# A change to a kernel

A Trainium2 kernel in raw Bass. Each change is traced through the code before it is run; then its result is given, and at the end why.

## The inputs

From the reference program:

~~~python
D_MODEL = 1024
BATCH = 1
SEQ = 1024
DEPTH = 1
D_MIX = D_MODEL
D_A = D_MIX // 2
D_B = D_MIX - D_A
CHUNK = 128
H_A = 4
HD_A = D_A // H_A
H_B = 4
HD_B = D_B // H_B
CONV_W = 31
D_FF = 4 * D_MODEL
IN_COLS = 2 * D_A + 2 * D_B
EPS = 1e-6
DEPTH_2 = 2
N_A_LAYERS = DEPTH_2 // 2
N_B_LAYERS = DEPTH_2 - N_A_LAYERS
QB = 128
DA_HEAD_DIM = 64
DA_HEADS = D_MODEL // (2 * DA_HEAD_DIM)
DA_QK = DA_HEADS * 2 * DA_HEAD_DIM
DA_V = DA_HEADS * 2 * DA_HEAD_DIM
DA_IN = 2 * DA_QK + DA_V + DA_V
LAMBDA_INIT = tuple(0.8 - 0.6 * math.exp(-0.3 * l) for l in range(N_A_LAYERS))
SB_HEAD_DIM = 64
SB_HEADS = D_MODEL // SB_HEAD_DIM
SB_W = SB_HEADS * SB_HEAD_DIM
SB_IN = SB_W + SB_W
ROPE_THETA = 500000.0
ROT_DIM = DA_HEAD_DIM // 4
RMS_EPS = 1e-6
_drawn_inputs = setup_inputs
def setup_inputs(seed=0):
    out = dict(first_inputs(seed))
    for name, value in second_inputs(seed + 1).items():
        if name != "x":
            out[name + "_2"] = value
    return out
def setup_inputs(seed=0):
    import zlib
    import numpy as np
    out = dict(_drawn_inputs(seed))
    spreads = {}
    factors = {'sgu_ln_g': 3.856,
     'sgu_ln_b': 8.0,
     'conv_ln_b': 4.939,
     'a_norm_2': 4.021,
     'a_q_norm_2': 8.0,
     'a_k_norm_2': 8.0,
     'a_lq1_2': 7.542,
     'a_lk1_2': 5.4,
     'a_lk2_2': 4.772,
     'a_subln_2': 6.245,
     'kv_norm_2': 7.005,
     'b_norm_2': 7.102}
    for name, (base, spread) in spreads.items():
        noise = np.random.default_rng([zlib.crc32(name.encode()), seed]).standard_normal(out[name].shape)
        drawn = base * np.exp(spread * noise) if base else spread * noise
        out[name] = __import__('jax').numpy.asarray(drawn.astype(out[name].dtype))
    for name, factor in factors.items():
        out[name] = (out[name] * factor).astype(out[name].dtype)
    return out
~~~

## The kernel

This version passes the check below. Parts that the changes do not touch are left out, as marked.

~~~python
import math
from contextlib import ExitStack
import concourse.bass as bass
from concourse import mybir
F32 = mybir.dt.float32
F16 = mybir.dt.float16
BF16 = mybir.dt.bfloat16
I32 = mybir.dt.int32
ALU = mybir.AluOpType
ACT = mybir.ActivationFunctionType
AX = mybir.AxisListType
P = 128
S = 1024
D = 1024
NT = S // P
EPS = 1e-6
# ... lines 17 to 31 left out
    def up(self, *key, by=1):
        self.n += by
        self.value[key] = self.n
        return self.sem, by
    def at(self, *key):
        return self.sem, self.value.get(key, 1)
    def last(self):
        return self.sem, self.n
class Nothing:
    def then_inc(self, sem, by):
        return self
# ... lines 43 to 45 left out
    def wait_ge(self, sem, value):
        if sem and self.passed.get(sem.name, 0) < value:
            self.passed[sem.name] = value
            if self.engine:
                self.engine.wait_ge(sem, value)
    def matmul(self, *a, **k):
        return self.engine.matmul(*a, **k) if self.engine else Nothing()
    def transpose(self, *a):
        return self.engine.transpose(*a) if self.engine else Nothing()
    def dma_start(self, *a):
        return self.engine.dma_start(*a) if self.engine else Nothing()
    def activation(self, *a, **k):
        return self.engine.activation(*a, **k) if self.engine else Nothing()
    def copy(self, *a):
        return self.engine.copy(*a) if self.engine else Nothing()
    def memset(self, *a):
        return self.engine.memset(*a) if self.engine else Nothing()
    def tensor_copy(self, *a):
        return self.engine.tensor_copy(*a) if self.engine else Nothing()
    def tensor_tensor(self, *a):
        return self.engine.tensor_tensor(*a) if self.engine else Nothing()
    def tensor_scalar(self, *a):
        return self.engine.tensor_scalar(*a) if self.engine else Nothing()
    def scalar_tensor_tensor(self, out, in0, scalar, in1, op0, op1):
        if not self.engine:
            return Nothing()
        return self.engine.scalar_tensor_tensor(out=out, in0=in0, scalar=scalar, in1=in1, op0=op0, op1=op1)
# ... lines 73 to 76 left out
    def tensor_reduce(self, *a, **k):
        return self.engine.tensor_reduce(*a, **k) if self.engine else Nothing()
    def reciprocal(self, *a):
        return self.engine.reciprocal(*a) if self.engine else Nothing()
# ... lines 81 to 89 left out
        self.turn, self.place, self.held, self.before, self.emptied = 0, {}, {}, {}, {}
    def again(self):
        self.turn, self.held = 0, {}
    def take(self, key, among=range(8)):
        i = among[self.turn % len(among)]
        self.turn += 1
        return self.take_at(key, i)
    def take_at(self, key, i):
        self.place[key], self.before[key] = i, self.held.get(i)
        self.held[i] = key
        return self.aps[i]
    def ap(self, key):
        return self.aps[self.place.get(key, 0)]
    def empty(self, keys, signal, *mark):
        up = signal.up(*mark)
        for key in keys:
            self.emptied[key] = signal.last()
        return up
    def free(self, key):
        return self.emptied.get(self.before[key], (None, 0))
# ... lines 110 to 130 left out
def block_kernel(nc, A):
    ctx = ExitStack()
    with ctx:
        def sb(name, shape, dt=F32):
            return ctx.enter_context(nc.sbuf_tensor(name, shape, dt))
        signals = {}
        def sig(name):
            if name not in signals:
                signals[name] = Signal(ctx.enter_context(nc.semaphore("s_" + name)))
            return signals[name]
        R0 = sb("R0", [P, 8192])
        R1 = sb("R1", [P, 8192])
        R2 = sb("R2", [P, 8192])
        R3 = sb("R3", [P, 4096 + 4 * (S + PAD)])
        RG = sb("RG", [P, 16384])
        WS = RG[:, 8192:16384]
        ident = sb("ident", [P, P])
        ones = sb("ones", [P, P])
        OV = sb("OV", [P, 2304])
# ... lines 150 to 155 left out
        sqb = OV[:, 1024:1536]
# ... lines 157 to 159 left out
        identb = sb("identb", [P, P], BF16)
        maskb = sb("maskb", [P, P], BF16)
        cols = sb("cols", [P, 60])
        PB = sb("PB", [P, 256])
        qg, kg, subln = PB[:, 0:64], PB[:, 64:128], PB[:, 128:256]
        lamt = sb("lamt", [P, 8])
# ... lines 166 to 173 stand in the diff
        orr = sb("orr", [P, 16])
        epst = sb("epst", [P, 1])
        PS = ctx.enter_context(nc.psum_tensor("PS", [P, 4096], F32))
        banks = Banks(PS)
# ... lines 178 to 184 stand in the diff
        def w_col(i, j):
            return col(72 + 3 * (i % 4) + j)
        def w_inv(i):
            return col(48 + i % 3)
        def w_scale(i, j=0):
            return col(51 + 2 * (i % 3) + j)
# ... lines 191 to 207 left out
        def view_kt(R):
            return R[:, 0:8192].rearrange("p (k n) -> p k n", k=8)
        def tokens4(a):
            return a.rearrange("p (t q) -> p t q", t=4)
        HT = R0[:, :].bitcast(F16).rearrange("p (t s k q) -> p t s k q", t=8, s=2, k=8)
# ... lines 213 to 224 left out
        def cols512(n):
            return slice(512 * n, 512 * n + 512)
# ... lines 227 to 239 left out
        V = R3[:, 0:4096].rearrange("p (t d) -> p t d", t=8)
# ... lines 241 to 248 left out
        FH = [R3[:, 4096 * i:4096 * i + 4096].bitcast(F16).rearrange("p (s k n) -> p s k n", s=2, k=4)
              for i in range(2)]
        pairs = cols[:, 0:16].rearrange("p (k o) -> p k o", k=8)
# ... lines 252 to 263 stand in the diff
        V2 = R2[:, :].bitcast(F16).rearrange("p (s t d) -> p s t d", s=2, t=8)
        Q2 = R3[:, 0:8192].bitcast(F16).rearrange("p (s k n) -> p s k n", s=2, k=8)
        EB = [WS[:, 1024 * i:1024 * i + 1024] for i in range(3)]
        EC = [WS[:, 3072 + 1025 * i:3072 + 1025 * i + 1025] for i in range(4)]
# ... lines 268 to 270 left out
        XB3 = view_kt(R1)
        OUT = [R3[:, 1024 * i:1024 * i + 1024] for i in range(8)]
        half_first = [(mi, n) for n in range(2) for mi in range(4)]
# ... lines 274 to 280 stand in the diff
        def down_order(c, n):
# ... lines 282 to 284 left out
        def tensor(e):
            full = sig("bank_full")
            def product_t(i, m, n, rhs, key):
                b = banks.take(key)
                e.wait_ge(*sig("weight").at(i))
                e.wait_ge(*banks.free(key))
                last = 3 if w_wide(i) else 7
                for k in range(last + 1):
                    for ws, hs in ((0, 0), (0, 1), (1, 0)):
                        mm = e.matmul(b, w_half(i, ws)[:, k, 128 * m:128 * m + 128], rhs(k, n, hs),
                                      start=(k == 0 and ws + hs == 0), stop=(k == last and ws == 1))
                mm.then_inc(*full.up(*key))
                last_product[i] = key
            def product_n(i, t, key):
# ... lines 299 to 301 left out
                for k in range(8):
                    for hs, ws in ((0, 0), (0, 1), (1, 0)):
                        mm = e.matmul(b, h_lhs(k, t, hs), w_half(i, ws)[:, k, :],
# ... lines 305 to 310 left out
            def sums(name, n, sq):
# ... lines 312 to 314 left out
                for t in range(4):
                    for k in range(2):
                        mm = e.matmul(b[:, t:t + 1], sq[:, k, 128 * t:128 * t + 128], ones[:, 0:1],
# ... lines 318 to 456 left out
            def qk_turn(u):
# ... lines 458 to 460 left out
                for h in range(4):
                    mm = e.transpose(b[:, 128 * h:128 * h + 128], qkb[:, u % 2, 128 * h:128 * h + 128], ident[:, :])
# ... lines 463 to 482 left out
            def turn(name, i, u, src16):
                both = i < 4
                if both:
                    b = [banks.take_at((name, u, 0), 4 + u % 2).bitcast(F16)]
                    b = [b[0][:, 0:512], b[0][:, 512:1024]]
                    e.wait_ge(*banks.free((name, u, 0)))
                else:
                    b = [banks.take_at((name, u, s), 4 + s).bitcast(F16) for s in range(2)]
                    e.wait_ge(*banks.free((name, u, 0)))
                    e.wait_ge(*banks.free((name, u, 1)))
                for s in range(2):
# ... lines 494 to 555 stand in the diff
                        spread("kv_norm_2", 0)
                    e.wait_ge(*sig("bank_dve").at("ot", 4 * n + 3, 1))
# ... lines 558 to 580 left out
            def gate_turn(i, among):
                for g in range(2):
# ... lines 583 to 585 left out
                    for k in range(4):
                        at = 512 * g + 128 * k
                        mm = e.transpose(b[:, 128 * k:128 * k + 128], GG[:, i, at:at + 128], ident[:, :])
# ... lines 589 to 639 left out
        def vector(e):
# ... lines 641 to 645 left out
            def power(inv, f, top, bits=14):
                e.tensor_scalar(inv, top, TINY, 2.0 ** -bits, ALU.max, ALU.mult).then_inc(*step.up())
                e.wait_ge(*step.last())
                e.tensor_scalar(inv.bitcast(I32), inv.bitcast(I32), EXPONENT, None,
                                ALU.bitwise_and).then_inc(*step.up())
                e.wait_ge(*step.last())
                return e.reciprocal(f, inv)
            def low_half(high, low, src, f):
                return e.scalar_tensor_tensor(low, src, f, high, ALU.mult, ALU.subtract)
# ... lines 655 to 667 left out
                e.tensor_tensor(w_scale(i, j), w_inv(i), inv, ALU.mult).then_inc(*sig("w_scale").up(i, j))
            def h_scale(i, norm):
                at = NORM[norm]
                scale(i, HINV[:, at:at + 1])
# ... lines 672 to 717 left out
            def bank_low(key, dst):
                e.wait_ge(*sig("bank_high").at(*key))
                e.scalar_tensor_tensor(dst, banks.ap(key), 2.0 ** -20, bank_high(key), ALU.mult,
                                       ALU.subtract).then_inc(*banks.empty([key], sig("bank_dve"), *key))
# ... lines 722 to 764 left out
            e.tensor_tensor_reduce(LB0[:, 256:320], LB0[:, 256:320], LB0[:, 320:384], 1.0, 0.0, ALU.mult, ALU.add,
                                   lamt[:, 1:2]).then_inc(*sig("lambda_sums").up())
            e.wait_ge(*sig("lambda_exp").at())
            e.tensor_scalar(lamt[:, 4:5], lamt[:, 3:4], -LAM0, None, ALU.add).then_inc(*step.up())
# ... lines 769 to 784 stand in the diff
                power(col(6 + j), col(118 + j), col(116 + j), 10).then_inc(*step.up())
                e.wait_ge(*step.last())
                e.tensor_scalar(g, g, col(118 + j), None, ALU.mult).then_inc(*sig("qk_gains").up(j))
            e.tensor_tensor(ssc, scl[:, 6:7], scl[:, 7:8], ALU.mult).then_inc(*sig("constants").up("ssc"))
# ... lines 789 to 796 left out
            def conv_first(m):
                e.wait_ge(*sig("glu").at(m, 1))
                e.tensor_scalar(MIX[:, 4 + m, :], G[:, m, 0:S], tap(0, m), gain("conv_b", m), ALU.mult,
                                ALU.add).then_inc(*sig("conv_dve").up(m, 0))
# ... lines 801 to 1023 left out
            def qk_low(u):
                key = ("qt", u)
                e.wait_ge(*sig("qk_high").at(u))
                e.tensor_tensor(qk_dst(u, 1), banks.ap(key).rearrange("p (h q) -> p h q", h=4), qk_dst(u, 0),
                                ALU.subtract).then_inc(*banks.empty([key], sig("bank_dve"), *key))
# ... lines 1029 to 1038 left out
            for c in range(2):
                for t in range(NT):
# ... lines 1041 to 1052 stand in the diff
                    h_scale(29, "a_norm_2")
            measure(30)
            convert(30)
            def turned_pair(name, i, u, dst16, out):
                b = banks.ap((name, u, 0)).bitcast(F16).rearrange("p (s j q) -> p s j q", s=2, j=4)[:, :, 0:i + 1, :]
                e.wait_ge(*full.at(name, u, 1))
                e.tensor_copy(dst16[:, :, 0:i + 1, :], b).then_inc(*banks.empty([(name, u, 0)], out, u))
            def turned_half(name, i, u, s, dst16, out):
                b = banks.ap((name, u, s)).bitcast(F16).rearrange("p (j q) -> p j q", j=8)[:, 0:i + 1, :]
                e.wait_ge(*full.at(name, u, s))
                e.tensor_copy(dst16[:, s, 0:i + 1, :], b).then_inc(*banks.empty([(name, u, s)], out, *((u,) if s else (u, 0))))
            def finish_tile(i):
# ... lines 1065 to 1068 left out
                e.tensor_tensor(o3, o3, r3, ALU.mult).then_inc(*step.up())
                e.wait_ge(*sig("gg_gain").at(i))
# ... lines 1071 to 1076 stand in the diff
                e.wait_ge(*(sig("o_gated_pool").at(i) if i < 4 or i == 7 else sig("o_gated_dve").at(i)))
                e.tensor_reduce(col(18 + i % 4), OO[:, 1024 * i:1024 * i + 1024], AX.X, ALU.max,
                                apply_absolute_value=True).then_inc(*step.up())
            def finish_end(bt4):
                e.wait_ge(*step.last())
# ... lines 1082 to 1143 stand in the diff
            for i in (4, 5, 6):
                finish_tile(i)
            for i in (7, 4, 5, 6):
                finish_top(i)
            finish_end(1)
# ... lines 1149 to 1155 stand in the diff
                        diagonal(("final_g", 1), ("kv_norm_2", 0), 0)
                        normalize("kv_norm_2", 0, X3, lambda k: SQ2[:, k, :])
# ... lines 1158 to 1261 left out
            for t in range(NT):
# ... lines 1263 to 1265 left out
                for c in range(2):
                    cc = col(96 + 2 * t + c)
                    e.wait_ge(*sig("weight").at(40 + c))
                    e.tensor_tensor(cc, w_inv(40 + c), col(63 + t), ALU.mult).then_inc(*sig("out_scale").up(t, c))
                    o = OUT[t][:, cols512(c)]
                    e.wait_ge(*full.at("xr", t, c))
                    e.wait_ge(*sig("bank_act").at("fo", t, c))
                    e.tensor_tensor(o, banks.ap(("xr", t, c)), o, ALU.add).then_inc(
                        *banks.empty([("xr", t, c)], sig("bank_dve"), "xr", t, c))
        def scalar(e):
            full = sig("bank_full")
            def convert(i):
                e.wait_ge(*sig("w_factor").at(i))
                j = {40: 39, 41: 37, 31: 28}.get(i, i - 3)
                if j >= 0:
# ... lines 1281 to 1288 stand in the diff
            def feed(i, use):
                if (i, use) in CONVERT:
                    convert(CONVERT[i, use])
            def squares(name, n, X, sq, *ready):
                for r in ready:
                    e.wait_ge(*r)
                e.activation(sq[:, 0:4, :], X[:, 0:4, cols512(n)], ACT.Square).then_inc(*sig("squares_act").up(name, n))
                e.wait_ge(*full.at("sums", name, n))
                e.wait_ge(*sig("constants").at("eps"))
                e.activation(st[:, 4 * n:4 * n + 4], banks.ap(("sums", name, n))[:, 0:4], ACT.Sqrt, bias=epst[:, 0:1],
                             scale=1.0 / D).then_inc(*banks.empty([("sums", name, n)], sig("root"), name, n))
# ... lines 1300 to 1305 left out
            def bank_high_act(key):
                e.wait_ge(*full.at(*key))
                e.activation(bank_high(key), banks.ap(key), ACT.Copy, scale=2.0 ** -20).then_inc(
                    *sig("bank_high").up(*key))
# ... lines 1310 to 1517 left out
            def spill():
                e.wait_ge(*sig("final_x").at(0, 7))
                e.wait_ge(*sig("final_x").at(1, 7))
                e.dma_start(xs, R1[:, :]).then_inc(*sig("spilled").up(by=16))
# ... lines 1522 to 1531 left out
            for c in range(2):
                for t in range(NT):
                    feed(26 + c, t + 1)
# ... lines 1535 to 1541 stand in the diff
                for c in range(2):
                    key = ("gg", t, c)
                    e.wait_ge(*full.at("gg", t, 1))
# ... lines 1545 to 1622 stand in the diff
                        normalize("kv_norm_2", 0, lambda k: SQ2[:, k, :], full.at("ao", 1, 3, 0))
                    feed(30 + c, 4 * n + mi + 1)
            for c in range(2):
                for z, (mi, n) in enumerate(half_first if c == 0 else tile_first):
# ... lines 1627 to 1714 left out
        def gpsimd(e):
# ... lines 1716 to 1775 left out
            def up(c):
                for z in range(8):
                    if c == 0 and z == 3:
                        normalize("norm2", 1, lambda k: SQ2n[:, k, :])
                    feed(UP[c], z + 1)
                e.wait_ge(*sig("ff_peak").at(c))
                across(col(121 + c % 2), col(112 + c % 2)).then_inc(*sig("ff_top").up(c))
# ... lines 1783 to 1821 left out
            for t in range(NT):
# ... lines 1823 to 1825 left out
                e.wait_ge(*sig("bank_act").at("gg", t, 1))
                e.tensor_tensor(gg, gg, subln.rearrange("p (o e) -> p o e", o=1).broadcast_to([P, 8, P]),
                                ALU.mult).then_inc(*sig("gg_gain").up(t))
            def finish_tile(i):
# ... lines 1830 to 1833 left out
                e.wait_ge(*sig("o_out").at(i, 1))
# ... lines 1835 to 1837 left out
                e.tensor_tensor(o, o, GG[:, i, :], ALU.mult).then_inc(*sig("o_gated_pool").up(i))
# ... lines 1839 to 1856 stand in the diff
            for n in range(2):
                for j, (c, mi) in enumerate([(c, mi) for c in range(2) for mi in range(4)]):
# ... lines 1859 to 1876 left out
            N = len(sb_units)
# ... lines 1878 to 1889 left out
        def sync(e):
# ... lines 1891 to 1896 left out
            for i in range(4):
                if i == 2:
                    load(0)
                e.dma_start(X0[:, 2 * i:2 * i + 2, :],
                            A["x"][0].rearrange("(t p) d -> p t d", p=P)[:, 2 * i:2 * i + 2, :]).then_inc(
# ... lines 1902 to 1908 stand in the diff
                load(i)
            e.wait_ge(*sig("bank_full").at("zb", 127))
# ... lines 1911 to 1916 left out
            for t in range(NT):
                for c in range(2):
                    e.wait_ge(*sig("bank_dve").at("xr", t, c))
                    e.dma_start(od[:, t, cols512(c)], OUT[t][:, cols512(c)]).then_inc(*sig("out").up(by=16))
# ... lines 1921 to 1928 stand in the diff
        def qk_dst(u, s):
            which, c, t = qk_units[u]
            return QT[:, t, s, 4 * c:4 * c + 4, :] if which == 0 else KTt[:, s, 4 * c:4 * c + 4, 128 * t:128 * t + 128]
# ... lines 1932 to 1938 left out
        def _(e):
            sync(Program(e))
        @block.scalar
        def _(e):
            scalar(Program(e))
        @block.vector
        def _(e):
            vector(Program(e))
        @block.gpsimd
        def _(e):
            gpsimd(Program(e))
        @block.tensor
        def _(e):
# ... lines 1952 to 1960 left out
    row, col = i[:, None], i[None, :]
# ... lines 1962 to 1989 left out
~~~

## The check

Each version is built for the chip and then run in the instruction-level simulator with its race detector on. The run must end, and the outputs must be finite and agree with the reference within bounds. A version can fail by a data race, a semaphore race, a deadlock, NaN or inf, wrong values, a read of memory that it has not written, or a refusal by the build. The simulator fills memory that was never written with NaN and refuses most reads of bytes that still belong to an earlier tile.

## Change 1, to the kernel above

~~~diff
--- before.py
+++ after.py
@@ -166,8 +166,8 @@
         st = sb("st", [P, 64])
         rs = sb("rs", [P, 64])
         dg = sb("dg", [P, 4, P])
-        mx = sb("mx", [P, 8])
-        ls = sb("ls", [P, 8])
+        mx = sb("mx", [P, 32])
+        ls = OV[:, 1792:1920]
         oss2 = sb("oss2", [P, 64])
         scl = sb("scl", [P, 128])
         oss = sb("oss", [P, 16])
@@ -178,7 +178,7 @@
         xs = nc.dram_tensor("xspill", [P, 8192], F32, kind="Internal").ap()
         xs2 = nc.dram_tensor("xspill2", [P, 8192], F32, kind="Internal").ap()
         HINV = scl[:, 0:6]
-        ssc, osc, wsc, ainv = scl[:, 14:15], scl[:, 15:17], lamt[:, 6:8], scl[:, 17:18]
+        ssc = scl[:, 14:15]
         ksc, zsc, nsc, vsc = (scl[:, 6 + 2 * i:8 + 2 * i] for i in range(4))
         def col(i, n=1):
             return scl[:, i:i + n]
@@ -252,12 +252,11 @@
         SQF = [SQ2n, SQ1]
         QT = R2[:, :].bitcast(F16).rearrange("p (t s k q) -> p t s k q", t=8, s=2, k=8)
         KTt = R3[:, 0:8192].bitcast(F16).rearrange("p (s k n) -> p s k n", s=2, k=8)
-        VV = R1[:, :].bitcast(F16).rearrange("p (s t d) -> p s t d", s=2, t=8)
+        VV = view_kt(R1)
         GG = R0[:, :].rearrange("p (t d) -> p t d", t=8)
-        EA = [WS[:, 1024 * i:1024 * i + 1024] for i in range(3)]
-        E2 = [WS[:, 3072 + 1024 * i:4096 + 1024 * i] for i in range(4)]
-        AD = [a.bitcast(F16).rearrange("p (s n) -> p s n", s=2) for a in E2]
-        AT = [a.bitcast(F16).rearrange("p (s j q) -> p s j q", s=2, j=8) for a in (OV[:, 0:1024], WS[:, 7168:8192])]
+        EA = [WS[:, 1024 * i:1024 * i + 1024] for i in range(4)]
+        E2 = [WS[:, 4096 + 1024 * i:5120 + 1024 * i] for i in range(3)]
+        AT = [OV[:, 0:1024], WS[:, 7168:8192]]
         OO = R2
         X3 = view_kt(R3)
         K2 = R1[:, :].bitcast(F16).rearrange("p (s k n) -> p s k n", s=2, k=8)
@@ -274,7 +273,25 @@
         tile_first = [(mi, n) for mi in range(4) for n in range(2)]
         q_units = [(c, t) for c in range(2) for t in range(4)] + [(c, t) for c in range(2) for t in range(4, 8)]
         qk_units = [(0, c, t) for c, t in q_units] + [(1, c, t) for c in range(2) for t in range(NT)]
-        da_units = [(i, h) for i in range(NT) for h in range(8)]
+        da_groups = [(i, range(h, h + n)) for i in range(NT) for n in [(4, 2, 1, 1, 1, 1, 1, 1)[i]]
+                     for h in range(0, 8, n)]
+        da_first = sum(i < 4 for i, _ in da_groups)
+        def da_bank(u, c):
+            if u < da_first:
+                return 2 * (u % 3) + c
+            return 2 * ((da_first + 2 * (u - da_first) + c) % 3)
+        def da_width(u):
+            i, hs = da_groups[u]
+            return len(hs) * 128 * (i + 1)
+        def da_scores(u, c):
+            b = da_bank(u, c)
+            return PS[:, 512 * b:512 * b + da_width(u)]
+        def da_scale(u, c, x=0):
+            return 8 * (u % 4) + c * len(da_groups[u][1]) + x
+        def halves(n):
+            return [(s, 512 * s, min(512, n - 512 * s)) for s in range((n + 511) // 512)]
+        def l_sum(c, i, h, n=1):
+            return ls[:, 64 * c + 8 * i + h:64 * c + 8 * i + h + n]
         sb_units = [(i, h) for i in range(NT) for h in range(16)]
         def width(i):
             return 128 * (i + 1)
@@ -494,62 +511,76 @@
                     for j in range(i + 1):
                         mm = e.transpose(b[s][:, 128 * j:128 * j + 128], src16[:, s, 128 * j:128 * j + 128], identh)
                     mm.then_inc(*full.up(name, u, s))
-            def finish_turn(bt4, among):
-                for t in range(4):
-                    i = 4 * bt4 + t
-                    for g in range(2):
-                        b = banks.take(("ot", i, g), among)
-                        e.wait_ge(*sig("o_gated_pool").at(i) if bt4 == 0 or t == 3 else sig("o_gated_dve").at(i))
-                        e.wait_ge(*banks.free(("ot", i, g)))
-                        for k in range(4):
-                            at = 1024 * i + 512 * g + 128 * k
-                            mm = e.transpose(b[:, 128 * k:128 * k + 128], OO[:, at:at + 128], ident[:, :])
-                        mm.then_inc(*full.up("ot", i, g))
+            def finish_turn(i, g, among):
+                b = banks.take(("ot", i, g), among)
+                e.wait_ge(*sig("o_gated_pool").at(i) if i < 4 or i == 7 else sig("o_gated_dve").at(i))
+                e.wait_ge(*banks.free(("ot", i, g)))
+                for k in range(4):
+                    at = 1024 * i + 512 * g + 128 * k
+                    mm = e.transpose(b[:, 128 * k:128 * k + 128], OO[:, at:at + 128], ident[:, :])
+                mm.then_inc(*full.up("ot", i, g))
             e.wait_ge(*sig("constants").at("mask_q"))
             e.wait_ge(*sig("constants").at("identh"))
             e.wait_ge(*sig("bank_dve").at("qt", 31))
-            N = len(da_units)
-            for u in range(N + 4):
+            def scores(u):
+                i, hs = da_groups[u]
+                w = width(i)
+                for c in range(2):
+                    for q in range(0, da_width(u), 512):
+                        banks.take_at(("za", u, c, q), da_bank(u, c) + q // 512)
+                        e.wait_ge(*banks.free(("za", u, c, q)))
+                for x, h in enumerate(hs):
+                    z = [da_scores(u, c)[:, w * x:w * x + w] for c in range(2)]
+                    for q in range(0, w, 512):
+                        n = min(512, w - q)
+                        for a, b in ((0, 0), (0, 1), (1, 0)):
+                            for c in range(2):
+                                pr = slice(64 * c, 64 * c + 64)
+                                e.matmul(z[c][:, q:q + n], QT[pr, i, a, h, :], KTt[pr, b, h, q:q + n],
+                                         start=(a + b == 0), stop=(a == 1))
+                    mm = [e.matmul(z[c][:, w - 128:w], identb[:, :], maskb[:, :], start=False, stop=True,
+                                   skip_group_check=True) for c in range(2)]
+                for c in range(2):
+                    mm[c].then_inc(*full.up("za", u, c))
+            def turn_a(v, part):
+                if 0 <= v < N and part < len(halves(da_width(v))):
+                    s, at, n = halves(da_width(v))[part]
+                    b = banks.take_at(("ta", v, s), 6)
+                    e.wait_ge(*sig("joined_a").at(v))
+                    e.wait_ge(*banks.free(("ta", v, s)))
+                    for x in range(0, n, 128):
+                        mm = e.transpose(b[:, x:x + 128], EA[v % 4][:, at + x:at + x + 128], ident[:, :])
+                    mm.then_inc(*full.up("ta", v, s))
+            N = len(da_groups)
+            for u in range(N + 3):
+                turn_a(u - 2, 0)
                 if u < N:
-                    i, h = da_units[u]
-                    w = width(i)
-                    for c in range(2):
-                        pr = slice(64 * c, 64 * c + 64)
-                        for q in range(0, w, 512):
-                            n = min(512, w - q)
-                            z = banks.take_at(("za", u, c, q), 2 * c + q // 512)
-                            e.wait_ge(*banks.free(("za", u, c, q)))
-                            for a, b in ((0, 0), (0, 1), (1, 0)):
-                                e.matmul(z[:, 0:n], QT[pr, i, a, h, :], KTt[pr, b, h, q:q + n],
-                                         start=(a + b == 0), stop=(a == 1))
-                        e.matmul(z[:, n - 128:n], identb[:, :], maskb[:, :], start=False, stop=True,
-                                 skip_group_check=True).then_inc(*full.up("za", u, c))
-                if u >= 4:
-                    i, h = da_units[u - 4]
-                    g, at = h // 4, AT[(u - 4) % 2]
-                    if h % 4 == 0:
-                        bo = banks.take_at(("pva", i, g), 6 + g)
-                        e.wait_ge(*banks.free(("pva", i, g)))
-                        e.wait_ge(*sig("bank_dve").at("vv", 1, NT - 1))
-                    bo = banks.ap(("pva", i, g))
-                    e.wait_ge(*sig("turned_a_act").at(u - 4) if i < 4 and u % 2 == 0 else sig("turned_a_dve").at(u - 4))
-                    if i >= 4:
-                        e.wait_ge(*sig("turned_a_act").at(u - 4))
-                    for j in range(i + 1):
-                        for a, b in ((0, 0), (0, 1), (1, 0)):
-                            mm = e.matmul(bo[:, 128 * (h % 4):128 * (h % 4) + 128], at[:, a, j, :],
-                                          VV[:, b, j, 128 * h:128 * h + 128],
-                                          start=(j + a + b == 0), stop=(j == i and a == 1))
-                    mm.then_inc(*full.up("pva", i, h))
-                if 3 <= u < N + 3:
-                    e.wait_ge(*sig("split_a").at(u - 3))
-                    turn("ta", da_units[u - 3][0], u - 3, AD[(u - 3) % 4])
-                if u == 51:
-                    finish_turn(0, (4, 5))
+                    scores(u)
+                turn_a(u - 2, 1)
+                if u >= 3:
+                    v = u - 3
+                    i, hs = da_groups[v]
+                    for x, h in enumerate(hs):
+                        if h % 4 == 0:
+                            banks.take_at(("pva", i, h // 4), 7)
+                            e.wait_ge(*banks.free(("pva", i, h // 4)))
+                            e.wait_ge(*sig("bank_act").at("vv", 1, NT - 1))
+                        bo = banks.ap(("pva", i, h // 4))
+                        for j in range(i + 1):
+                            at = width(i) * x + 128 * j
+                            e.wait_ge(*sig("turned_a").at(v, at // 512))
+                            mm = e.matmul(bo[:, 128 * (h % 4):128 * (h % 4) + 128], AT[v % 2][:, at:at + 128],
+                                          VV[:, j, 128 * h:128 * h + 128], start=(j == 0), stop=(j == i))
+                    mm.then_inc(*full.up("pva", i, hs[-1]))
+                if da_first + 16 <= u < da_first + 24:
+                    x = u - da_first - 16
+                    finish_turn(x // 2, x % 2, (6,))
             for n in range(2):
                 for j, (c, mi) in enumerate([(c, mi) for c in range(2) for mi in range(4)]):
                     if n == 0 and j == 4:
-                        finish_turn(1, range(8))
+                        for i in range(4, 8):
+                            finish_turn(i, 0, range(8))
+                            finish_turn(i, 1, range(8))
                     if n == 1 and j == 2:
                         sums("kv_norm_2", 0, SQ2)
                     if n == 1 and j == 4:
@@ -769,16 +800,6 @@
             e.wait_ge(*step.last())
             e.tensor_tensor(lamt[:, 5:6], lamt[:, 4:5], lamt[:, 2:3], ALU.subtract).then_inc(*step.up())
             e.wait_ge(*step.last())
-            e.tensor_scalar(wsc[:, 0:1], lamt[:, 5:6], -1.0, None, ALU.mult).then_inc(*step.up())
-            e.wait_ge(*step.last())
-            e.tensor_tensor(wsc[:, 1:2], lamt[:, 5:6], wsc[:, 0:1], ALU.max).then_inc(*step.up())
-            e.wait_ge(*step.last())
-            e.tensor_scalar(wsc[:, 1:2], wsc[:, 1:2], 1.0, None, ALU.add).then_inc(*step.up())
-            e.wait_ge(*step.last())
-            power(ainv, col(120), wsc[:, 1:2]).then_inc(*step.up())
-            e.wait_ge(*step.last())
-            e.tensor_tensor(wsc[:, 1:2], col(120), lamt[:, 5:6], ALU.mult)
-            e.tensor_copy(wsc[:, 0:1], col(120)).then_inc(*step.up())
             for g, j in ((qg, 0), (kg, 1)):
                 e.tensor_reduce(col(116 + j), g, AX.X, ALU.max, apply_absolute_value=True).then_inc(*step.up())
                 e.wait_ge(*step.last())
@@ -1041,12 +1062,8 @@
                     feed(26 + c, t + 1)
                     if (c, t) == (0, 0):
                         qk_low(31)
-                    bank_low(("vv", c, t), VV[:, 1, t, cols512(c)])
                     if t == 0:
-                        e.tensor_scalar(osc[:, c:c + 1], w_inv(26 + c), HINV[:, 3:4], 2.0 ** 20, ALU.mult,
-                                        ALU.mult).then_inc(*step.up())
-                        e.wait_ge(*step.last())
-                        e.tensor_tensor(osc[:, c:c + 1], osc[:, c:c + 1], ainv, ALU.mult).then_inc(*sig("osc").up(c))
+                        h_scale(26 + c, "a_norm_2")
             for t in range(NT):
                 if t == 0:
                     h_scale(28, "a_norm_2")
@@ -1071,6 +1088,12 @@
                 e.wait_ge(*step.last())
                 e.tensor_tensor(o, o, GG[:, i, :], ALU.mult).then_inc(*sig("o_gated_dve").up(i))
             def finish_start(bt4):
+                l1, m = l_sum(0, 4 * bt4, 0, 32), oss2[:, 32 * bt4:32 * bt4 + 32]
+                e.wait_ge(*sig("exp").at(da_first - 1 if bt4 == 0 else len(da_groups) - 1, 1))
+                e.tensor_tensor(l1, l1, l1, ALU.mult).then_inc(*step.up())
+                e.wait_ge(*step.last())
+                e.wait_ge(*sig("o_sum").at(4 * bt4 + 3, 1))
+                e.scalar_tensor_tensor(m, l1, EPS * P, m, ALU.mult, ALU.add).then_inc(*sig("o_mean").up(bt4))
                 e.wait_ge(*sig("o_root").at(bt4))
                 e.reciprocal(rs[:, 32:64], st[:, 32:64]).then_inc(*sig("o_rs").up(bt4))
             def finish_top(i):
@@ -1082,62 +1105,68 @@
                 e.tensor_reduce(col(123), col(18, 4), AX.X, ALU.max).then_inc(*sig("o_peak").up(bt4))
                 e.wait_ge(*sig("o_top").at(bt4))
                 power(col(61 + bt4), col(125 + bt4), col(124)).then_inc(*sig("o_factor").up(bt4))
-            def finish_low(bt4):
-                for i in range(4 * bt4, 4 * bt4 + 4):
-                    for g in range(2):
-                        key = ("ot", i, g)
-                        e.wait_ge(*sig("o_high").at(i, g))
-                        low_half(HT[:, i, 0, 4 * g:4 * g + 4, :], HT[:, i, 1, 4 * g:4 * g + 4, :],
-                                 banks.ap(key).rearrange("p (k q) -> p k q", k=4), col(125 + bt4)).then_inc(
-                            *banks.empty([key], sig("bank_dve"), *key))
-            N = len(da_units)
+            def finish_low(i, g):
+                key = ("ot", i, g)
+                e.wait_ge(*sig("o_high").at(i, g))
+                low_half(HT[:, i, 0, 4 * g:4 * g + 4, :], HT[:, i, 1, 4 * g:4 * g + 4, :],
+                         banks.ap(key).rearrange("p (k q) -> p k q", k=4), col(125 + i // 4)).then_inc(
+                    *banks.empty([key], sig("bank_dve"), *key))
+            def top(u, sides):
+                n, w = len(da_groups[u][1]), width(da_groups[u][0])
+                c, m = sides[0], da_scale(u, sides[0])
+                if len(sides) == 2:
+                    b = 512 * da_bank(u, 0)
+                    z = PS[:, b:b + 1024].rearrange("p (c k) -> p c k", c=2)[:, :, 0:n * w]
+                    z = z.rearrange("p c (h k) -> p c h k", h=n)
+                    m = mx[:, m:m + 2 * n]
+                    out = m.rearrange("p (c h) -> p c h", c=2)
+                else:
+                    z, m = da_scores(u, c), mx[:, m:m + 1]
+                    out = m
+                e.wait_ge(*full.at("za", u, sides[-1]))
+                e.tensor_reduce(out, z, AX.X, ALU.max, negate=True).then_inc(*step.up())
+                e.wait_ge(*step.last())
+                e.tensor_scalar(m, m, ssc, None, ALU.mult).then_inc(*sig("top_a").up(u, sides[-1]))
+            N = len(da_groups)
             e.wait_ge(*sig("constants").at("ssc"))
             for u in range(N + 4):
-                if u < N:
-                    w = width(da_units[u][0])
-                    for c in range(2):
-                        j = 2 * (u % 4) + c
-                        z = PS[:, 1024 * c:1024 * c + 1024]
-                        e.wait_ge(*full.at("za", u, c))
-                        e.tensor_reduce(mx[:, j:j + 1], z[:, 0:w], AX.X, ALU.max, negate=True).then_inc(*step.up())
-                        e.wait_ge(*step.last())
-                        e.tensor_tensor(mx[:, j:j + 1], mx[:, j:j + 1], ssc, ALU.mult).then_inc(*sig("top_a").up(u, c))
+                if u < da_first:
+                    top(u, (0, 1))
+                elif u < N:
+                    top(u, (0,))
+                    top(u, (1,))
                 if 1 <= u < N + 1:
                     v = u - 1
-                    w, j = width(da_units[v][0]), 2 * (v % 4)
-                    a, a2 = EA[v % 3], E2[v % 4]
+                    i, hs = da_groups[v]
+                    w, n = width(i), len(hs)
+                    a, a2 = EA[v % 4], E2[v % 3]
+                    ri, ro = oss[:, 8 * (v % 2):8 * (v % 2) + n], oss[:, 8 * (v % 2) + 4:8 * (v % 2) + 4 + n]
                     e.wait_ge(*sig("exp").at(v, 1))
-                    e.reciprocal(oss[:, j:j + 2], ls[:, j:j + 2]).then_inc(*step.up())
+                    e.reciprocal(ri, l_sum(1, i, hs[0], n)).then_inc(*step.up())
                     e.wait_ge(*step.last())
-                    e.tensor_tensor(oss[:, j:j + 2], oss[:, j:j + 2], wsc, ALU.mult).then_inc(*step.up())
+                    e.scalar_tensor_tensor(ro, l_sum(0, i, hs[0], n), lamt[:, 5:6], ri, ALU.mult,
+                                           ALU.mult).then_inc(*step.up())
                     e.wait_ge(*step.last())
-                    e.tensor_scalar(a2[:, 0:w], a2[:, 0:w], oss[:, j + 1:j + 2], None, ALU.mult).then_inc(*step.up())
-                    e.wait_ge(*step.last())
-                    e.scalar_tensor_tensor(a[:, 0:w], a[:, 0:w], oss[:, j:j + 1], a2[:, 0:w], ALU.mult,
-                                           ALU.add).then_inc(*sig("joined_a").up(v))
-                if u >= 4 and da_units[u - 4][1] % 4 == 3:
-                    i, h = da_units[u - 4]
-                    c0 = 8 * i + 4 * (h // 4)
-                    e.wait_ge(*sig("o_square").at(i, h // 4))
+                    for x in range(n):
+                        ax = a[:, w * x:w * x + w]
+                        join = e.scalar_tensor_tensor(ax, a2[:, w * x:w * x + w], ro[:, x:x + 1], ax, ALU.mult, ALU.add)
+                    join.then_inc(*sig("joined_a").up(v))
+                if u >= 4 and da_groups[u - 4][1][-1] % 4 == 3:
+                    i, hs = da_groups[u - 4]
+                    g = hs[-1] // 4
+                    c0 = 8 * i + 4 * g
+                    e.wait_ge(*sig("o_square").at(i, g))
                     e.tensor_reduce(oss2[:, c0:c0 + 4], sqb.rearrange("p (h e) -> p h e", h=4), AX.X,
-                                    ALU.add).then_inc(*sig("o_sum").up(i, h // 4))
-                if 3 <= u < N + 3:
-                    v = u - 3
-                    i = da_units[v][0]
-                    if v >= 2:
-                        e.wait_ge(*full.at("pva", *da_units[v - 2]))
-                    if i >= 4:
-                        turned_half("ta", i, v, 1, AT[v % 2], sig("turned_a_dve"))
-                    elif v % 2:
-                        turned_pair("ta", i, v, AT[v % 2], sig("turned_a_dve"))
-                if u == 37:
+                                    ALU.add).then_inc(*sig("o_sum").up(i, g))
+                if u == da_first + 5:
                     finish_start(0)
-                if 40 <= u < 48 and u % 2 == 0:
-                    finish_top((u - 40) // 2)
-                if u == 48:
+                if u in (da_first + 8, da_first + 10, da_first + 12, da_first + 13):
+                    finish_top({8: 0, 10: 1, 12: 2, 13: 3}[u - da_first])
+                if u == da_first + 15:
                     finish_end(0)
-                if u == 51:
-                    finish_low(0)
+                if da_first + 17 <= u < da_first + 25:
+                    x = u - da_first - 17
+                    finish_low(x // 2, x % 2)
             measure(31)
             convert(31)
             finish_start(1)
@@ -1149,7 +1178,9 @@
             for n in range(2):
                 for j, (c, mi) in enumerate([(c, mi) for c in range(2) for mi in range(4)]):
                     if n == 0 and j == 4:
-                        finish_low(1)
+                        for i in range(4, 8):
+                            finish_low(i, 0)
+                            finish_low(i, 1)
                     if n == 1 and j == 2:
                         squares("kv_norm_2", 0, X3, SQ2, full.at("ot", 7, 1), sig("bank_dve").at("ao", 1, 3, 0))
                     if n == 1 and j == 4:
@@ -1281,8 +1312,7 @@
                     e.wait_ge(*full.at(*last_product.get(j, ())))
                 if i == 31:
                     e.wait_ge(*full.at("pva", NT - 1, 7))
-                    e.wait_ge(*sig("joined_a").at(63))
-                    e.wait_ge(*sig("split_a").at(63))
+                    e.wait_ge(*sig("joined_a").at(len(da_groups) - 1))
                 if i == 41:
                     e.wait_ge(*full.at("pvb", NT - 1, 15))
                 e.activation(w_slot(i)[:, 0:4096], w_raw(i), ACT.Copy, scale=w_col(i, 2)).then_inc(*sig("w_high").up(i))
@@ -1535,7 +1565,10 @@
                     if (c, t) == (0, 0):
                         qk_high(31)
                     e.wait_ge(*sig("spilled").at())
-                    bank_high_act(("vv", c, t))
+                    e.wait_ge(*full.at("vv", c, t))
+                    e.wait_ge(*sig("w_scale").at(26 + c, 0))
+                    e.activation(VV[:, t, cols512(c)], banks.ap(("vv", c, t)), ACT.Copy, scale=w_scale(26 + c)).then_inc(
+                        *banks.empty([("vv", c, t)], sig("bank_act"), "vv", c, t))
             for t in range(NT):
                 if t == NT - 1:
                     convert(30)
@@ -1545,78 +1578,72 @@
                     e.wait_ge(*sig("w_scale").at(28 + c, 0))
                     e.activation(GG[:, t, cols512(c)], banks.ap(key), ACT.Silu, scale=w_scale(28 + c)).then_inc(
                         *banks.empty([key], sig("bank_act"), *key))
-            def finish_high(bt4):
-                e.wait_ge(*sig("o_factor").at(bt4))
-                for i in range(4 * bt4, 4 * bt4 + 4):
-                    for g in range(2):
-                        key = ("ot", i, g)
-                        e.wait_ge(*full.at(*key))
-                        e.activation(HT[:, i, 0, 4 * g:4 * g + 4, :], banks.ap(key).rearrange("p (k q) -> p k q", k=4),
-                                     ACT.Copy, scale=col(125 + bt4)).then_inc(*sig("o_high").up(i, g))
+            def finish_high(i, g):
+                key = ("ot", i, g)
+                e.wait_ge(*sig("o_factor").at(i // 4))
+                e.wait_ge(*full.at(*key))
+                e.activation(HT[:, i, 0, 4 * g:4 * g + 4, :], banks.ap(key).rearrange("p (k q) -> p k q", k=4),
+                             ACT.Copy, scale=col(125 + i // 4)).then_inc(*sig("o_high").up(i, g))
             def finish_root(bt4):
-                e.wait_ge(*sig("o_sum").at(4 * bt4 + 3, 1))
+                e.wait_ge(*sig("o_mean").at(bt4))
                 if bt4:
                     e.wait_ge(*sig("o_rs").at(0))
-                e.activation(st[:, 32:64], oss2[:, 32 * bt4:32 * bt4 + 32], ACT.Sqrt, bias=epst[:, 0:1],
-                             scale=1.0 / P).then_inc(*sig("o_root").up(bt4))
-            N = len(da_units)
+                e.activation(st[:, 32:64], oss2[:, 32 * bt4:32 * bt4 + 32], ACT.Sqrt, scale=1.0 / P).then_inc(*sig("o_root").up(bt4))
+            def turned(v, part):
+                if 0 <= v < N and part < len(halves(da_width(v))):
+                    s, at, n = halves(da_width(v))[part]
+                    e.wait_ge(*full.at("ta", v, s))
+                    if v >= 2:
+                        i, hs = da_groups[v - 2]
+                        e.wait_ge(*full.at("pva", i, hs[-1]))
+                    e.copy(AT[v % 2][:, at:at + n], banks.ap(("ta", v, s))[:, 0:n]).then_inc(
+                        *banks.empty([("ta", v, s)], sig("turned_a"), v, s))
+            def exp(u, c):
+                i, hs = da_groups[u]
+                w = width(i)
+                out = EA[u % 4] if c == 0 else E2[u % 3]
+                e.wait_ge(*sig("top_a").at(u, c) if u >= da_first else sig("top_a").at(u, 1))
+                if c == 0 and u >= 4:
+                    e.wait_ge(*full.at("ta", u - 4, halves(da_width(u - 4))[-1][0]))
+                if c == 1 and u >= 3:
+                    e.wait_ge(*sig("joined_a").at(u - 3))
+                held = [("za", u, c, q) for q in range(0, da_width(u), 512)]
+                for x, h in enumerate(hs):
+                    j = da_scale(u, c, x)
+                    ex = e.activation(out[:, w * x:w * x + w], da_scores(u, c)[:, w * x:w * x + w], ACT.Exp,
+                                      bias=mx[:, j:j + 1], scale=ssc, accum_out=l_sum(c, i, h))
+                ex.then_inc(*banks.empty(held, sig("exp"), u, c))
+            N = len(da_groups)
             for u in range(N + 4):
                 if u < N:
-                    w = width(da_units[u][0])
-                    for c in range(2):
-                        j = 2 * (u % 4) + c
-                        z = PS[:, 1024 * c:1024 * c + 1024]
-                        out = EA[u % 3] if c == 0 else E2[u % 4]
-                        e.wait_ge(*sig("top_a").at(u, c))
-                        if c == 0 and u >= 3:
-                            e.wait_ge(*sig("split_a").at(u - 3))
-                        if c == 1 and u >= 4:
-                            e.wait_ge(*full.at("ta", u - 4, 1))
-                        held = [("za", u, c, q) for q in range(0, w, 512)]
-                        e.activation(out[:, 0:w], z[:, 0:w], ACT.Exp, bias=mx[:, j:j + 1], scale=ssc,
-                                     accum_out=ls[:, j:j + 1]).then_inc(*banks.empty(held, sig("exp"), u, c))
-                if 2 <= u < N + 2:
-                    v = u - 2
-                    w = width(da_units[v][0])
-                    e.wait_ge(*sig("joined_a").at(v))
-                    e.copy(AD[v % 4][:, 0, 0:w], EA[v % 3][:, 0:w]).then_inc(*sig("high_a").up(v))
-                if u >= 4 and da_units[u - 4][1] % 4 == 3:
-                    i, h = da_units[u - 4]
-                    g = h // 4
+                    exp(u, 0)
+                if u >= 4 and da_groups[u - 4][1][-1] % 4 == 3:
+                    i, hs = da_groups[u - 4]
+                    g = hs[-1] // 4
                     bo = banks.ap(("pva", i, g))
-                    e.wait_ge(*full.at("pva", i, h))
-                    e.wait_ge(*sig("osc").at(g))
+                    e.wait_ge(*full.at("pva", i, hs[-1]))
                     if (i, g) != (0, 0):
                         e.wait_ge(*(sig("o_sum").at(i, 0) if g else sig("o_sum").at(i - 1, 1)))
-                    e.activation(sqb, bo, ACT.Square, scale=osc[:, g:g + 1]).then_inc(*sig("o_square").up(i, g))
-                    e.activation(OO[:, 1024 * i + 512 * g:1024 * i + 512 * g + 512], bo, ACT.Copy,
-                                 scale=osc[:, g:g + 1]).then_inc(*banks.empty([("pva", i, g)], sig("o_out"), i, g))
-                if 3 <= u < N + 3:
-                    v = u - 3
-                    i = da_units[v][0]
-                    if i >= 4 or v % 2 == 0:
-                        if v >= 2:
-                            e.wait_ge(*full.at("pva", *da_units[v - 2]))
-                        if i >= 4:
-                            b = banks.ap(("ta", v, 0)).bitcast(F16).rearrange("p (j q) -> p j q", j=8)[:, 0:i + 1, :]
-                            e.wait_ge(*full.at("ta", v, 0))
-                            e.copy(AT[v % 2][:, 0, 0:i + 1, :], b).then_inc(
-                                *banks.empty([("ta", v, 0)], sig("turned_a_act"), v))
-                        else:
-                            b = banks.ap(("ta", v, 0)).bitcast(F16).rearrange("p (s j q) -> p s j q", s=2, j=4)
-                            e.wait_ge(*full.at("ta", v, 1))
-                            e.copy(AT[v % 2][:, :, 0:i + 1, :], b[:, :, 0:i + 1, :]).then_inc(
-                                *banks.empty([("ta", v, 0)], sig("turned_a_act"), v))
-                if u == 37:
+                    e.activation(sqb, bo, ACT.Square).then_inc(*sig("o_square").up(i, g))
+                    e.copy(OO[:, 1024 * i + 512 * g:1024 * i + 512 * g + 512], bo).then_inc(
+                        *banks.empty([("pva", i, g)], sig("o_out"), i, g))
+                turned(u - 2, 1)
+                if u < N:
+                    exp(u, 1)
+                turned(u - 1, 0)
+                if u == da_first + 5:
                     finish_root(0)
-                if u == 51:
-                    finish_high(0)
+                if da_first + 17 <= u < da_first + 25:
+                    x = u - da_first - 17
+                    finish_high(x // 2, x % 2)
             convert(31)
             finish_root(1)
             for n in range(2):
                 for j, (c, mi) in enumerate([(c, mi) for c in range(2) for mi in range(4)]):
                     if n == 0 and j == 4:
-                        finish_high(1)
+                        for i in range(4, 8):
+                            finish_high(i, 0)
+                            finish_high(i, 1)
                     if n == 1 and j == 2:
                         squares("kv_norm_2", 0, X3, SQ2, full.at("ot", 7, 1), sig("bank_dve").at("ao", 1, 3, 0))
                     if n == 1 and j == 4:
@@ -1839,18 +1866,9 @@
             def finish_peak(bt4):
                 e.wait_ge(*sig("o_peak").at(bt4))
                 across(col(124), col(123)).then_inc(*sig("o_top").up(bt4))
-            N = len(da_units)
-            for u in range(N + 4):
-                if 2 <= u < N + 2:
-                    v = u - 2
-                    w = width(da_units[v][0])
-                    e.wait_ge(*sig("high_a").at(v))
-                    e.tensor_tensor(AD[v % 4][:, 1, 0:w], EA[v % 3][:, 0:w], AD[v % 4][:, 0, 0:w],
-                                    ALU.subtract).then_inc(*sig("split_a").up(v))
-                if 38 <= u < 46 and u % 2 == 0:
-                    finish_tile((u - 38) // 2)
-                if u == 48:
-                    finish_peak(0)
+            for i in range(4):
+                finish_tile(i)
+            finish_peak(0)
             measure(31)
             finish_tile(7)
             finish_peak(1)
@@ -1902,7 +1920,7 @@
                     *sig(f"x_in{i}").up(by=16))
             for i in range(1, 32):
                 load(i)
-            e.wait_ge(*sig("bank_full").at("za", 63, 1))
+            e.wait_ge(*sig("bank_full").at("za", len(da_groups) - 1, 1))
             e.wait_ge(*sig("spilled").at())
             e.dma_start(R3[:, 0:8192], xs).then_inc(*sig("x_back").up(by=16))
             for i in range(32, 42):
@@ -1921,8 +1939,6 @@
             e.wait_ge(*sig("out").last())
         def bank_high(key):
             name, c, *at = key
-            if name == "vv":
-                return VV[:, 0, at[0], cols512(c)]
             if name == "v2":
                 return V2[:, 0, at[0], cols512(c)]
             return (K2 if name == "k2" else Q2)[:, 0, 4 * c + at[0], cols512(at[1])]
~~~

### Trace

1. Hunks in order.
- Allocation: `mx` grows to 32 columns; `ls` becomes `OV[:, 1792:1920]`.
- Scales: `osc`, `wsc` and `ainv` go.
- Views: `VV` becomes fp32 over R1; four `EA`, three `E2`, two fp32 `AT`; `AD` goes.
- Planning: `da_groups`, `da_first`, `da_bank`, `da_scale`, `halves`, `l_sum`.
- TensorE: scores in banks 0-5, `ta` in bank 6, `pva` in bank 7, `ot` for tiles 0-3 also in bank 6, one half-tile per trip.
- VectorE: `wsc` chain removed; `h_scale(26 + c)`; `finish_start` adds `o_mean`; `finish_low(i, g)`; `top`; new join.
- ScalarE: `vv` evacuation, `finish_high(i, g)`, `turned`, `exp`, new loop.
- GpSimd: the split work goes. Sync: the last `za` key changes. `bank_high` loses `vv`.

2. Counts. i=0 gives 2 groups, i=1 gives 4, i=2 and i=3 give 8 each, so `da_first` = 22. Tiles 4-7 give 32 more, so N = 54. Widths below 22 are 512, 512, 384, 512, each one bank; above they are 640, 768, 896, 1024, each two banks and two halves.

3. Do score banks collide? u=19 holds banks 2,3 and u=20 holds 4,5. At u=22, c=0 takes 2,3 and c=1 takes 4,5. u=23 takes 0,1 (from u=21) and 2,3 (from u=22, c=0). Each q has its own key and `banks.free` wait, and `held` in `exp` lists the same keys. For u<22, ACT waits `top_a(u, 1)` before reading, so DVE's two-bank reduce is finished. For u>=22 the two sides lie in different banks. Closed.

4. Do several heads in one bank break accumulation? At u=0 the heads use columns 0, 128, 256, 384. The Trainium skill's page "PSUM — Partial Sum Buffer" states that a starting matmul clears the written bits of the whole bank on its quadrants, but not the data. Head 0 has received its mask matmul before head 1 starts, and receives nothing more. c=0 and c=1, which use different row tiles, write different banks. `pva` also finishes one head before the next. Closed.

5. Buffers. `WS` holds EA at 0-4096, E2 at 4096-7168 and AT[1] at 7168-8192, without overlap. EA reuse waits `full.at("ta", u - 4, last)`; E2 reuse waits `joined_a(u - 3)`; AT reuse waits `pva` of v-2. `da_scale` fills at most 8 columns per slot, and slot reuse after four trips follows DVE's wait on `exp(v, 1)`. AT[0] is OV 0:1024, `sqb` is 1024:1536, `ls` is 1792:1920. Other OV views lie in left-out lines, so overlap with `ls` cannot be settled there.

6. Arithmetic. The join gives E1 + (l1·lamt5/l2)·E2, which is l1 times the desired difference, with lamt5 the negative lambda. `finish_start` forms l1²·EPS·P + sum, and the root scales it by 1/P, so the l1 factor cancels after normalization. `VV` now carries its real scale through `w_scale(26 + c)`, for which `h_scale` was added, so removing `osc` is consistent. The squares of `l_sum(0, 0, 0, 32)` happen at DVE u=27, after join 21 at u=22. Closed.

7. Ordinary pipeline order, u>=24. TensorE issues `turn_a(u-2, 0)`, scores(u), `turn_a(u-2, 1)`, PV(u-3). scores(u) needs `exp(u-1, 0)` and `exp(u-2, 1)`. ACT reaches `exp(u-1, 0)` after `turned(u-3, 0)`, whose transpose was at TensorE trip u-1. `turn_a(u-2, 1)` needs `turned(u-2, 0)`, at the end of ACT trip u-1, and its transpose opens TensorE trip u. `joined_a(u-2)` comes in DVE trip u-1. No cycle in this steady part.

8. Bank 6 has a second user. At the end of TensorE trip 38, `da_first + 16 <= u` holds, x=0, and `finish_turn(0, 0, (6,))` takes bank 6 with key ("ot", 0, 0). It can run: `ta(36, 1)` is emptied by `turned(36, 1)` in ACT trip 38, before `exp(38, 1)`, and tile 0 is gated by the Pool chain begun at DVE trip 27. Who empties it? Only `finish_low`: `banks.empty([key], sig("bank_dve"), *key)`. DVE calls it under `if da_first + 17 <= u < da_first + 25`, thus first at u=39, at the end of that trip.

9. Does TensorE need bank 6 before that point? Trip 39 begins with `turn_a(u - 2, 0)`, v=37. v=37 has i=5, width 768, so part 0 exists. `banks.take_at(("ta", v, s), 6)` stores `before` = ("ot", 0, 0), then `e.wait_ge(*banks.free(("ta", v, s)))` waits for that `bank_dve` value. The wait stands ahead of `scores(u)` for u=39.

10. Can DVE reach `finish_low(0, 0)` without scores(39)? DVE trip 39 begins with `top(u, (0,))`, since 22 <= 39 < 54, and that executes `e.wait_ge(*full.at("za", u, sides[-1]))` with u=39. `full` for ("za", 39, 0) is incremented only in `scores(39)`, behind TensorE's blocked wait. DVE cannot pass, so `finish_low(0, 0)` never issues.

11. Might the wait be already satisfied or skipped? `bank_dve` is counted through `signal.up`; the value for ("ot", 0, 0) lies above that of ("qt", 31), which TensorE waited on earlier, and the new DVE attention trips raise no other `bank_dve` between. `passed` cannot hold the value either, because it is first asked for here. The semaphore stays one step short.

12. ACT confirms the cycle from a second side. `finish_high(0, 0)`, which `finish_low` awaits through `o_high`, stands at the end of ACT trip 39, behind `exp(39, 0)`; that waits `top_a(39, 0)`, which also needs scores(39). The Trainium skill's page "PSUM — Partial Sum Buffer" calls the ScalarE and VectorE queues strict FIFO and says matmuls start in program order. The only reordering on TensorE is a weight load pulled ahead, which cannot carry scores(39) past a semaphore wait.

13. Remaining places. `finish_turn` for tiles 4-7 uses `range(8)` after the loop, with `finish_high` and `finish_low` at the matching j == 4 points, so no score wait intervenes. GpSimd's `finish_tile` for tiles 0-3 and `finish_peak(0)` follow signals from DVE trips 27-37, before the stall. The last `za` key, (53, 1), exists. `Sqrt` without a bias and `Square` with no scale are ordinary forms.

14. Weighing. The unseen OV views leave a smaller doubt about `ls`. The certain fault is the cycle at trip 39: TensorE waits in `turn_a(37, 0)` for `finish_low(0, 0)`, DVE waits in `top(39, (0,))` for scores(39), and scores(39) stand behind TensorE's wait. It does not depend on timing. The forecast is that the run stops there, with VectorE, TensorE and ScalarE waiting on each other.

Verdict before the run: it deadlocks (chance of passing: 3 in 100).

### Result

The version deadlocked.

~~~text
DeadlockException: Deadlock detected!
simulate(): machine quiescent with 32 timeline(s) still parked — deadlock:
  core 0 I-119: parked on SemWait { wait: SyncWait { sync_type: semaphore, id: 100, ant_name: Some("s_bank_full"), wait_mode: sem_ge_imm, wait_value: Some(644), wait_reg: None }, receive_overhead_ns: 0 }
  core 0 I-1386: parked on SemWait { wait: SyncWait { sync_type: semaphore, id: 100, ant_name: Some("s_bank_full"), wait_mode: sem_ge_imm, wait_value: Some(565), wait_reg: None }, receive_overhead_ns: 8 }
  core 0 I-15527: parked on SemWait { wait: SyncWait { sync_type: semaphore, id: 123, ant_name: Some("s_bank_dve"), wait_mode: sem_ge_imm, wait_value: Some(240), wait_reg: None }, receive_overhead_ns: 29 }
[cut]
~~~

## Trying a fix

Steps 8 to 10 found it: `s_bank_dve` 240 fits ("ot", 0, 0). Counting back from 644, ("za", 53, 1), gives 565 as ("ta", 37, 0), so ScalarE likely parks in trip 38's `turned(37, 0)`. Repair: TensorE starts in trip 39; `finish_high` precedes `turned(u - 1, 0)`.

~~~diff
--- before.py
+++ after.py
@@ -573,6 +573,6 @@
                                           VV[:, j, 128 * h:128 * h + 128], start=(j == 0), stop=(j == i))
                     mm.then_inc(*full.up("pva", i, hs[-1]))
-                if da_first + 16 <= u < da_first + 24:
-                    x = u - da_first - 16
+                if da_first + 17 <= u < da_first + 25:
+                    x = u - da_first - 17
                     finish_turn(x // 2, x % 2, (6,))
             for n in range(2):
@@ -1631,10 +1631,10 @@
                 if u < N:
                     exp(u, 1)
+                if da_first + 17 <= u < da_first + 25:
+                    x = u - da_first - 17
+                    finish_high(x // 2, x % 2)
                 turned(u - 1, 0)
                 if u == da_first + 5:
                     finish_root(0)
-                if da_first + 17 <= u < da_first + 25:
-                    x = u - da_first - 17
-                    finish_high(x // 2, x % 2)
             convert(31)
             finish_root(1)
~~~

In trip 39 `turned(37, 1)` frees bank 6 for ("ot", 0, 0). `finish_high`, then `finish_low`, empty it without needing scores(40) or ("ta", 38, 0), so trip 40 can start. The same order holds through trip 46. Counts follow each engine's program order. The remaining risk is a fault hidden behind the stall, such as an overlap of `ls` with left-out views or a numerical bound, which leaves a pass likely but not certain. Chance of passing: 80 in 100.

The patched version passed the check.

The pass, in the simulator and not on a chip, confirms that the stall is gone; it tests neither hunk alone. By the code both are needed: each alone leaves a drain behind work that TensorE issues later. The patch cures the fault and keeps the interleaving. It issues these turns one trip later, and in those trips `turned(u - 1, 0)` issues after `finish_high`. By the code, keeping the original TensorE range would also remove the cycle, with `finish_high` and `finish_low` one trip earlier and the same ScalarE move; that version was not run.

## Why change 1 failed

The deciding rule is that no wait may need, through any chain of signals, work issued behind it on its own queue. The earlier kernel kept it. It ran `finish_turn(0, (4, 5))` at u == 51 after that trip's scores and "ta" turn, and the high and low halves stood at the end of u == 51, so no drain needed a score not yet issued. The PSUM skill page's order for VectorE and TensorE leaves the cycle on a chip too (not run).

The trace in hindsight. Steps 8 to 10 decided it, and they hold. Step 12 follows ScalarE to `exp(39, 0)`, but the counts place its actual stop earlier, at `turned(37, 0)` in trip 38, inside the same cycle: 565 is ("ta", 37, 0), and only `turned` waits for that value. That place matters for the repair, since a later TensorE turn alone would leave `finish_high` behind a "ta" turn that waits for it. The deadlock did not by itself settle step 5's doubt about the left-out OV views. The patched version's pass, which leaves `ls` where it is, shows no failure from it in the simulator.

To carry over. When a change slips an extra user into a bank that a pipelined loop reuses each trip, check that neither the drain of that user nor anything the drain awaits stands, on its own queue, behind a wait for work that the loop issues only after its next wait for that bank.
